# A change to a kernel

A Trainium2 kernel in raw Bass. Each change is traced through the code before it is run; then its result is given, and at the end why.

## The inputs

From the reference program:

~~~python
D_MODEL = 1024
BATCH = 1
SEQ = 256
DEPTH = 2
CTX_LEN = 256
GRID_W = 64
N_EVEN = (DEPTH + 1) // 2
N_ODD = DEPTH // 2
A_GROUPS = 4
A_GROUP_DIM = 128
A_WIDTH = A_GROUPS * A_GROUP_DIM
A_CHUNK = 128
B_HEADS = 4
B_HEAD_DIM = 128
B_WIDTH = B_HEADS * B_HEAD_DIM
B_CONV = 3
GDN_CHUNK = 64
AB_SPLITS = (A_WIDTH, 2 * A_WIDTH, 2 * A_WIDTH + 3 * B_WIDTH, 2 * A_WIDTH + 4 * B_WIDTH,
             2 * A_WIDTH + 4 * B_WIDTH + 2 * B_HEADS)
AB_IN = 2 * A_WIDTH + 4 * B_WIDTH + 4 * B_HEADS
AB_MIX = A_WIDTH + B_WIDTH
C_HEADS = 8
C_NOPE = 128
C_ROPE = 64
C_VDIM = 128
C_Q_LORA = 384
C_KV_LORA = 256
C_IN = C_Q_LORA + C_KV_LORA + C_ROPE
Q_BLOCK = 128
ROPE_THETA = 10000.0
D_FF = 2816
FFN_CONV = 3
EPS = 1e-6
DEPTH_2 = 1
HEAD_DIM = 64
MIX_WIDTH = D_MODEL
N_HEADS_A = (MIX_WIDTH // 2) // HEAD_DIM
N_HEADS_B = (MIX_WIDTH // 2) // HEAD_DIM
D_NOPE = HEAD_DIM
D_ROPE = HEAD_DIM // 2
KV_RANK = 2 * HEAD_DIM
V_DIM = HEAD_DIM
IDX_HEADS = 8
IDX_DIM = HEAD_DIM
TOPK_MAX = 256
def setup_inputs(seed=0):
    out = dict(first_inputs(seed))
    for name, value in second_inputs(seed + 1).items():
        if name != "x":
            out[name + "_2"] = value
    return out
def setup_inputs(seed=0):
    import zlib
    import numpy as np
    out = dict(_drawn_inputs(seed))
    spreads = {}
    factors = {'a_ln_g': 5.429,
     'a_ln_b': 7.828,
     'b_norm_g': 3.759,
     'mla_q_norm_g': 8.0,
     'mla_kv_norm_g': 4.925,
     'kv_norm_g_2': 8.0,
     'norm_cross_g_2': 8.0,
     'norm_mem_g_2': 8.0,
     'norm_mlp_g_2': 9.67,
     'norm_final_g_2': 7.434}
    for name, (base, spread) in spreads.items():
        noise = np.random.default_rng([zlib.crc32(name.encode()), seed]).standard_normal(out[name].shape)
        drawn = base * np.exp(spread * noise) if base else spread * noise
        out[name] = __import__('jax').numpy.asarray(drawn.astype(out[name].dtype))
    for name, factor in factors.items():
        out[name] = (out[name] * factor).astype(out[name].dtype)
    return out
~~~

## The kernel

This version passes the check below. Parts that the changes do not touch are left out, as marked.

~~~python
from contextlib import ExitStack
import concourse.bass as bass
from concourse import mybir
P = 128
D = 1024
KC = D // P
SEQ = 256
T2 = 2 * SEQ
D_FF = 2816
FC = D_FF // P
D_FF_2 = 4096
HEADS = 4
EPS = 1e-6
NEG = -1e30
TAKEN = -3e38
BLOCK_CHUNKS = 8
BLOCK = BLOCK_CHUNKS * P
COLS = [("cond", 2 * KC), ("ada_b", 96), ("norm1", 16), ("norm2", 16), ("bconv", 36), ("dt_bias", 1), ("a_log", 1),
        ("a_ln_g", 4), ("a_ln_b", 4), ("b_norm", 1), ("mla_q", 3), ("mla_kv", 2), ("fconv", 2 * 2 * FC * 3),
        ("final1", 8), ("mix", 8), ("kv2", 1), ("cross", 8), ("mem", 8), ("mlp", 8), ("final2", 8), ("eps", 1), ("one", 1)]
COL_AT = {}
_n = 0
for _name, _w in COLS:
    COL_AT[_name] = _n
    _n += _w
# ... lines 26 to 32 stand in the diff
    GDN_AT[_name] = _n
    _n += _w
NGDN = _n
# ... lines 36 to 40 left out
STAGES = [("in0", 25, 25), ("out0", 8, 8), ("up0", 44, 44), ("dn0", 24, 8), ("in1", 6, 6), ("uq", 5, 12), ("ukv_k", 2, 8),
# ... lines 42 to 63 left out
A_FIRST = 16
# ... lines 65 to 67 left out
def tables():
# ... lines 69 to 74 left out
    for d in range(2):
        for s in (1, 2, 4, 8, 16, 32):
            pair = (j // (2 * s)) == (i // (2 * s))
# ... lines 78 to 92 left out
    cm, sm = rope(np.concatenate([np.floor(t / 64)[:, None] * inv, (t % 64)[:, None] * inv], axis=1), 64)
    inv64 = (f(10000.0) ** (-np.arange(0, 64, 2, dtype=f) / f(64))).astype(f)
    inv32 = (f(10000.0) ** (-np.arange(0, 32, 2, dtype=f) / f(32))).astype(f)
    c64, s64 = rope(t[:, None] * inv64, 64)
    c32, s32 = rope(t[:, None] * inv32, 32)
    q, k = np.arange(SEQ)[:, None], np.arange(SEQ)[None, :]
    back = q - k
    count = sum(((back >= 0) & (back <= w) & (back % dil == 0)).astype(f) for w, dil in ((128, 1), (512, 4), (2048, 16)))
# ... lines 101 to 107 stand in the diff
    f = np.float32
    z = lambda *s: np.zeros(s, f)
    tr = lambda m: np.ascontiguousarray(m.T.reshape(KC, P, -1).transpose(1, 0, 2))
    def tiles(w, pad=0):
        k, m = w.shape
        b = w.reshape(k // P, P, m // P, P).transpose(2, 1, 0, 3)
        if pad:
            b = np.concatenate([b, z(b.shape[0], P, pad, P)], axis=2)
# ... lines 116 to 138 left out
    pairs = np.array([[j, FC + j] for j in range(FC)]).ravel()
# ... lines 140 to 185 left out
def count_signals():
    n = 0
    for name, nb, nt in STAGES:
        b, t = B0[name], T0[name]
        if name in ("uq", "ukv_k"):
            per = 3 if name == "uq" else 2
# ... lines 192 to 202 left out
        elif name in ("in2_v", "xv"):
# ... lines 204 to 214 left out
def two_blocks_kernel(nc, x_in, mem_in, a_head, a_stream, cond_rows, w_stream, cols, gdn_tables, late_tables, ident, ws_t, bs_row, ln_rows, w_uk, w_uv, out):
    F32, F32R = mybir.dt.float32, mybir.dt.float32r
    ALU, ACT, AX = mybir.AluOpType, mybir.ActivationFunctionType, mybir.AxisListType
    ds = bass.ds
    ctx = ExitStack()
    with ctx:
# ... lines 221 to 223 left out
        def place(name, shape, dt=F32):
            size = 4
            for s in shape[1:]:
                size *= s
            size = -(-size // 32) * 32
            t = nc.alloc_sbuf_tensor_at(name, shape, dt, offset=cursor[0])
            cursor[0] += size
            assert cursor[0] <= end, (name, cursor[0] - end)
            return t
# ... lines 233 to 237 left out
        X = place("x", [P, KC, T2])
        C = place("cols_sb", [P, NCOLS])
        MOD = place("mod", [P, 2, 6, KC, 2])
        GM = place("gains", [P, 2, 2, KC, 2])
        ID = place("ident_sb", [P, P])
        ONES = place("ones", [P, P])
        STD = place("std", [P, T2])
        SM = place("small", [P, 72])
# ... lines 246 to 249 left out
        HH = place("h_high", [P, KC, T2], F32R)
        HL = place("h_low", [P, KC, T2], F32R)
# ... lines 252 to 284 left out
        QKV = place("qkv", [P, 12, T2])
# ... lines 286 to 302 left out
        S = place("state", [P, 2, HEADS, P])
# ... lines 304 to 314 left out
        LTAB = place("late_tab", [P, NLATE])
# ... lines 316 to 329 left out
        cursor[0] = late
        PJ = place("proj", [P, 22, SEQ])
# ... lines 332 to 343 stand in the diff
        VC = place("cross_v", [P, 2, 1024])
        cursor[0] = late
# ... lines 346 to 352 left out
        cursor[0] = late_end
        WL2 = place("w_low2", [P, 2, BLOCK], F32R)
# ... lines 355 to 361 stand in the diff
            return n % 2 if late_block < 0 else (B0["in1"] % 2, 1 - B0["in1"] % 2, 2, 3)[late_block % 4]
        def slot_before(n):
# ... lines 364 to 367 left out
        def wh(n):
            return WH[:, slot(n), :] if slot(n) < 2 else WH2[:, slot(n) - 2, :]
        def wl(n):
            return WL[:, slot(n), :] if slot(n) < 2 else WL2[:, slot(n) - 2, :]
        PL = [ctx.enter_context(nc.psum_tensor(f"proj{i}", [P, 512], F32)) for i in range(2)]
        BK = [ctx.enter_context(nc.psum_tensor(f"bank{i}", [P, 512], F32)) for i in range(6)]
        MROWS = [BK[1], BK[5], PL[0], PL[1]]
        ROWS = [(BK[0], BK[1]), (PL[0], PL[1])]
        SUMS = [BK[i] for i in (0, 2, 3, 4)]
        OUT_BANKS = (PL, BK[0:2])
        def bank(i, a, b):
# ... lines 379 to 383 left out
        def ltab(name, j=0, w=SEQ):
            return LTAB[:, LATE_AT[name] + j * w:LATE_AT[name] + (j + 1) * w]
        def sem(name):
            return ctx.enter_context(nc.semaphore(name))
# ... lines 388 to 398 left out
        dve_step, act_step = sem("dve_step"), sem("act_step")
# ... lines 400 to 403 left out
        sc_w, sc_v, sc_s, sc_state = ([sem(f"{n}{d}") for d in range(2)] for n in ("scan_w", "scan_v", "scan_s", "scan_state"))
        names = ("rp_m rp_d at_s at_m at_p at_n at_t at_pt at_o at_hi at_y ol_out ol_o ix_l ix_r ix_a we_t we_ready ct_t ct_out "
# ... lines 406 to 422 stand in the diff
        ROPE2 = [(PJ[:, i, :], T0["in2"] + i, "32" if i in (4, 5, 7) else "64") for i in (10, 11, 12, 13, 8, 4, 5, 7, *range(14, 22))]
        SIDE = 16
        ROTATE_AT = {j: [r for r in (2 * j, 2 * j + 1) if r < len(ROPE2)] for j in range(SIDE)}
# ... lines 426 to 429 left out
        def q_decayed(st, q):
            tl, d = q // 2, q % 2
            at = st * SEQ + tl * P
# ... lines 433 to 448 left out
        def _(pe):
# ... lines 450 to 481 left out
            def norm_sum(name, c=0, count=1):
# ... lines 483 to 491 left out
                if count:
                    last.then_inc(n_ss, count)
# ... lines 494 to 503 left out
            for g in range(4):
                pe.wait_ge(a_first[g], 16)
                for k in range(KC):
                    at = COL_AT["cond"] + 2 * k
# ... lines 508 to 610 left out
            for st in range(2):
# ... lines 612 to 682 left out
                for k in range(4):
# ... lines 684 to 691 left out
                    for d in range(2):
                        _, q, po = chunk_place(st, k, d)
# ... lines 694 to 750 left out
            def project(name, x, width, ready=None, loops=2):
                if ready:
                    first_tiles(name, x, width, ready)
                    for s in (2, 3):
                        tile(B0[name] + s, T0[name] + s, x, width)
                with pe.Fori(1 if ready else 0, loops) as i:
                    for s in range(4):
                        tile(B0[name] + s, T0[name] + s, x, width, 4 * i)
# ... lines 759 to 808 left out
            def rotate(tiles, r0, some):
                for i in some:
# ... lines 811 to 814 left out
                    mm(BK[2 + i % 2][:, 0:SEQ], ltab("perm32" if which == "32" else "perm64", 0, P), x, start=True, stop=True).then_inc(A["rp_m"], 1)
            pe.wait_ge(late_in, 16)
            for b in range(2):
                rotate(ROPE1, 0, (2 * b, 2 * b + 1))
                moving("ukv_v", CKH, CKL, 0, (b,), 4, 1)
# ... lines 820 to 831 stand in the diff
                        pe.wait_ge(A["at_n"], ly.a0 + p + 1)
                        for k in range(ly.kt):
                            last = nc.tensor.transpose(BK[2 + p % 2][:, k * P:(k + 1) * P], PB[:, p % 3, k * P:(k + 1) * P], ID[:])
                        last.then_inc(A["at_t"], 1)
                    if a >= 3:
# ... lines 837 to 845 stand in the diff
                q, po = slice(qt * P, (qt + 1) * P), 64 * (h % 2)
                mm(o[:], MQ[:, h, q], KN[:, h, :], start=True, stop=False)
                return mm(o[:], MQ[po:po + 64, 8 + h // 2, q], KR[po:po + 64, :], start=False, stop=True)
            def mla_values(h, qt, pt):
                for k in range(4):
                    last = mm(BK[4 + h % 2][:, qt * P:(qt + 1) * P], VT[:, k, h * P:(h + 1) * P], pt[:, k, :], start=(k == 0), stop=(k == 3))
# ... lines 852 to 870 left out
            for j in range(SIDE):
# ... lines 872 to 878 left out
                if j == 2:
# ... lines 880 to 883 left out
                    for qt in range(2):
                        last = nc.tensor.transpose(BK[5][:, qt * P:(qt + 1) * P], PJ[:, 6, qt * P:(qt + 1) * P], ID[:])
                    last.then_inc(A["ct_t"], 1)
                if j in INDEX_AT:
                    pe.wait_ge(A["rp_d"], len(ROPE1) + 5)
                    for c in range(4 * (j - INDEX_AT[0]), 4 * (j - INDEX_AT[0]) + 4):
                        qt, h = c // 8, c % 8
# ... lines 891 to 897 stand in the diff
                    for h in (2 * (j - LATENT_AT[0]), 2 * (j - LATENT_AT[0]) + 1):
                        po = 64 * (h % 2)
                        if h >= 2:
                            pe.wait_ge(A["ql_out"], h - 1)
                        mm(BK[2 + h % 2][:, 0:SEQ], WUK[po:po + 64, h // 2, :], PJ[po:po + 64, h // 2, :], start=True, stop=True).then_inc(A["ql_m"], 1)
            pe.wait_ge(A["rp_d"], len(ROPE1) + len(ROPE2))
            pe.wait_ge(tile_out, T0["out2"] + 2)
            pe.wait_ge(A["ix_r"], 16)
            pe.wait_ge(A["ql_out"], 8)
# ... lines 907 to 939 stand in the diff
            def cross_scores(h, qt, o):
                q = slice(qt * P, (qt + 1) * P)
                mm(o[:, 0:SEQ], QC[:, 2 * h, q], KCR[:, 2 * h, :], start=True, stop=False)
                return mm(o[:, 0:SEQ], QC[:, 2 * h + 1, q], KCR[:, 2 * h + 1, :], start=False, stop=True)
            def cross_values(h, qt, pt):
                o = BK[4 + h % 2][:, 0:512].rearrange("p (c q) -> p c q", c=2)
                for c in range(2):
                    for k in range(2):
# ... lines 948 to 954 stand in the diff
                for m in range(2):
                    t = T0["dn2"] + m
                    free_bank(t, 2 * i)
                    for k in range(32):
                        n, w = B0["dn2"] + 4 * m + k // 8, slice(k % 8 * P, (k % 8 + 1) * P)
# ... lines 960 to 970 left out
        def _(sp):
# ... lines 972 to 980 left out
            for g in range(4):
                m = slice(4 * g, 4 * g + 4)
                sp.dma_start(A16[:, m, :], a_head[m].rearrange("m p n -> p m n")).then_inc(a_first[g], 16)
                if g == 0:
                    sp.dma_start(X[:], x_in).then_inc(x_ready, 16)
# ... lines 986 to 1023 left out
            for k in range(0, KC, 4):
                sp.wait_ge(n_xn, NORM_C0["final2"] + k + 4)
                sp.dma_start(out[:, k:k + 4, :], X[:, k:k + 4, LAT]).then_inc(out_done, 16)
            sp.wait_ge(out_done, 32)
        @block.gpsimd
        def _(pool):
# ... lines 1030 to 1047 left out
            for st in range(2):
# ... lines 1049 to 1058 left out
                for k, (lev, q) in enumerate(LEVELS):
# ... lines 1060 to 1066 left out
                    mask = gtab("lev", 6 * (q % 2) + lev).unsqueeze(1).to_broadcast([P, HEADS, P])
# ... lines 1068 to 1103 left out
        MODF = MOD[:].rearrange("p a b c d -> p (a b c d)")
# ... lines 1105 to 1123 left out
        def _(act):
            f = nc.scalar.activation
            steps = [0]
            def link(ins):
                steps[0] += 1
                ins.then_inc(act_step, 1)
                act.wait_ge(act_step, steps[0])
# ... lines 1131 to 1259 left out
            def values(st, k):
                for tl, at in enumerate(TURNS[st]):
                    if k - at in (1, 2):
                        y, d = 2 * st + tl, k - at - 1
                        act.wait_ge(G["gv_t"], y + 1)
                        for h in range(HEADS):
                            last = f(VB[:, 2 * tl + d, h, :], PL[0][:, h * P:(h + 1) * P], ACT.Identity, scale=GTOK[:, y, 32 + 4 * d + h:33 + 4 * d + h])
                        last.then_inc(G["gv_vb"], 1)
# ... lines 1268 to 1326 left out
            def up(layer, ah, width):
# ... lines 1328 to 1337 left out
                def high(p, i):
                    act.wait_ge(act_done, FC * layer + p + 1 + 2 * i)
                    f(ahf[:, ds(p * width + 2 * width * i, width)], A32[:, 0:width], ACT.Copy).then_inc(act_hi, 1)
# ... lines 1341 to 1364 left out
            def project(name, evac, loops=2):
                with act.Fori(0, loops) as i:
                    for s in range(4):
                        split(B0[name] + s + lead(name), 4 * i)
                        evac(s, i)
            def copy_to(name, flat, width):
                def evac(s, i):
                    done(T0[name] + s, 4 * i)
                    f(flat[:, ds(s * width + 4 * width * i, width)], PL[(T0[name] + s) % 2][:, 0:width], ACT.Copy).then_inc(tile_out, 1)
# ... lines 1374 to 1377 left out
            for m, o in enumerate([CQ[:, 0, :], CQ[:, 1, :], CQ[:, 2, :], CKV[:, 0, :], CKV[:, 1, :], KR[:]]):
                split(B0["in1"] + m + lead("in1"))
                done(T0["in1"] + m)
                f(o, PL[(T0["in1"] + m) % 2][:, 0:o.shape[1]], ACT.Copy).then_inc(tile_out, 1)
# ... lines 1382 to 1393 left out
            def walk(name, place_of, beside=None):
                nb, nt = next((b, t) for s, b, t in STAGES if s == name)
                events = [(DONE_BLOCK[B0[name] + b], 0, b) for b in range(nb)] + [(DONE_TILE[T0[name] + t], 1, t) for t in range(nt)]
                for _, is_tile, j in sorted(events):
                    if is_tile:
                        o = place_of(j)
                        done(T0[name] + j)
                        f(o, PL[(T0[name] + j) % 2][:, 0:o.shape[1]], ACT.Copy).then_inc(tile_out, 1)
# ... lines 1402 to 1416 left out
            def attend(ly, out_bank, out_chunks):
                for a in range(ly.steps):
                    w = ly.kt * P
                    if a < ly.n:
                        r = a % 3
# ... lines 1422 to 1452 stand in the diff
            residuals("dn1", 3, "final1")
            act.wait_ge(n_ss, NORM_I["mix"] + 2)
            for t in range(2):
                last = f(STD[:, t:t + 1], SUMS[t][:, 0:1], ACT.Sqrt, scale=1.0 / D, bias=col("eps"))
            last.then_inc(n_root, 1)
            act.wait_ge(n_std, NORM_I["mix"] + 1)
            f(STD[:, 2:4], STD[:, 16:18], ACT.Sqrt, scale=1.0 / D, bias=col("eps")).then_inc(n_root, 1)
            norm_high("mix")
            project("in2", copy_to("in2", PJF, SEQ), 5)
            for m in (20, 21):
                split(B0["in2"] + m + lead("in2"))
                done(T0["in2"] + m)
                f(PJ[:, m, :], PL[(T0["in2"] + m) % 2][:, 0:SEQ], ACT.Copy).then_inc(tile_out, 1)
            walk("in2_v", lambda m: VBK[:, m, :])
            norm("kv2", lambda k: (tile_out, T0["in2"] + 9))
            for j in range(SIDE):
                if j < 8:
                    split(B0["xk"] + j + lead("xk"))
                    done(T0["xk"] + j)
                    f(KCR[:, j, :], PL[(T0["xk"] + j) % 2][:, 0:SEQ], ACT.Copy).then_inc(tile_out, 1)
                else:
                    split(B0["xv"] + j - 8 + lead("xv"))
                    if j % 4 == 3:
                        for m in (2 * (j // 12), 2 * (j // 12) + 1):
                            t = T0["xv"] + m
                            done(t)
                            f(VC[:, m % 2, m // 2 * 512:(m // 2 + 1) * 512], PL[t % 2][:], ACT.Copy).then_inc(tile_out, 1)
                if j == 2:
                    act.wait_ge(A["ct_t"], 1)
                    f(CTK[:], BK[5][:, 0:SEQ].rearrange("p (k c) -> p k c", k=2), ACT.Copy).then_inc(A["ct_out"], 1)
                if j in INDEX_AT:
                    for c in range(4 * (j - INDEX_AT[0]), 4 * (j - INDEX_AT[0]) + 4):
# ... lines 1485 to 1497 stand in the diff
            residuals("xo", 1, "mlp")
            AHF2 = AH2[:].rearrange("p a b -> p (a b)")
            with act.Fori(0, 8) as i:
                for s in range(4):
# ... lines 1502 to 1505 left out
                    f(C1[:, s % 2, 0:SEQ], PL[t % 2][:, 0:SEQ], ACT.Relu).then_inc(tile_out, 1)
# ... lines 1507 to 1510 left out
        def _(dve):
            v = nc.vector
            steps = [0]
            def link(ins):
                steps[0] += 1
                ins.then_inc(dve_step, 1)
                dve.wait_ge(dve_step, steps[0])
            def low(n, off=0):
# ... lines 1519 to 1521 left out
                v.tensor_tensor(wl(n), RAW[:, n % 4, :], wh(n), ALU.subtract).then_inc(w_low, 1)
            def modulation(first, n, b=None):
                bias = C[:, COL_AT["ada_b"] + first:COL_AT["ada_b"] + first + n].unsqueeze(2).to_broadcast([P, n, 2])
# ... lines 1525 to 1527 left out
            def gains(layer, which):
                at = COL_AT["norm1" if which == 0 else "norm2"] + KC * layer
                g = C[:, at:at + KC].unsqueeze(2).to_broadcast([P, KC, 2])
                return v.scalar_tensor_tensor(GM[:, layer, which, :, :], MOD[:, layer, 3 * which + 1, :, :], 1.0, g, ALU.add, ALU.mult)
            def norm_factor(name):
# ... lines 1533 to 1535 left out
                v.reciprocal(STD[:, 8:8 + nt], STD[:, 0:nt]).then_inc(n_std, 1)
            def norm(name):
# ... lines 1538 to 1552 left out
                for k in range(nch):
                    src = norm_src(name, k)
                    o = TMP[:, k, 0:width] if name in SPLIT else src
                    if name in MODULATED:
                        for x, s in streams(name):
                            ins = v.scalar_tensor_tensor(o[:, x], src[:, x], GM[:, layer, part // 3, k, s:s + 1], BK[0][:, x], ALU.mult, ALU.mult)
                    else:
                        gain = {"cq": "mla_q", "ckv": "mla_kv"}.get(name, name)
                        ins = v.scalar_tensor_tensor(o, src, col(gain, k), BK[0][:, 0:width], ALU.mult, ALU.mult)
                    ins.then_inc(n_xn, 1)
# ... lines 1563 to 1566 left out
            def two_norms():
# ... lines 1568 to 1579 left out
                for k in range(KC + 1):
                    if k < KC:
                        v.scalar_tensor_tensor(TMP[:, k, CTX], X[:, k, LAT], gain[:, k:k + 1], BK[0][:, CTX], ALU.mult, ALU.mult).then_inc(n_xn, 1)
                    if k:
                        dve.wait_ge(n_hi, NORM_S0["mix"] + k)
                        v.tensor_tensor(norm_dst("mix", k - 1, 1), TMP[:, k - 1, CTX], norm_dst("mix", k - 1, 0), ALU.subtract).then_inc(n_lo, 1)
# ... lines 1586 to 1592 left out
            def add(name, m, gate, width, it=0, per=0):
# ... lines 1594 to 1614 left out
            def mod_tile(j, cond, products, off=0):
                dve.wait_ge(a_landed[j % 2], 16 * (j // 2 + 1) + 8 * off)
                w = AR[:, j % 2, :]
                for s, o in enumerate((products[:], w)):
                    if s == 0:
                        dve.wait_ge(m_acc, 2 * j + 1 + 2 * off)
                    v.scalar_tensor_tensor(o, w, 1.0, cond[:, s, :], ALU.mult, ALU.mult,
                                           accum_out=MODF[:, ds(2 * (A_FIRST + j) + s + 2 * off, 1)]).then_inc(m_acc, 1)
# ... lines 1623 to 1714 left out
            for st in range(2):
# ... lines 1716 to 1766 left out
                for k in range(4):
                    n = 4 * st + k
                    for d in range(2):
                        _, q, po = chunk_place(st, k, d)
# ... lines 1771 to 1798 left out
            def project(name, width=None, gate=None, loops=2):
                with dve.Fori(0, loops) as i:
                    for s in range(4):
                        if width:
                            add(name, s, gate, width, i, 4)
                        low(B0[name] + s + lead(name), 4 * i)
            def up(layer, ah, al, width):
# ... lines 1806 to 1816 left out
                def low_part(p, i):
                    dve.wait_ge(act_hi, FC * layer + p + 1 + 2 * i)
                    o = ds(p * width + 2 * width * i, width)
                    v.tensor_tensor(alf[:, o], A32[:, 0:width], ahf[:, o], ALU.subtract).then_inc(act_lo, 1)
# ... lines 1821 to 1890 left out
            def rotate(tiles, r0, some):
                for i in some:
# ... lines 1893 to 1895 left out
                    v.tensor_tensor(RT[:, i % 2, :], BK[2 + i % 2][:, 0:SEQ], ltab(sin), ALU.mult)
                    link(v.tensor_tensor(x, x, ltab(cos), ALU.mult))
                    v.tensor_tensor(x, x, RT[:, i % 2, :], ALU.add).then_inc(A["rp_d"], 1)
            dve.wait_ge(late_in, 16)
# ... lines 1900 to 1929 stand in the diff
            up(1, AH1, AL1, SEQ)
            down(1, SEQ)
            two_norms()
            project("in2", loops=5)
            for k in range(KC):
                x = X[:, k, LAT]
                v.scalar_tensor_tensor(x, x, col("final1", k), BK[0][:, LAT], ALU.mult, ALU.mult).then_inc(n_xn, 1)
# ... lines 1937 to 1940 left out
            causal = LTAB[:, LATE_AT["causal"]:LATE_AT["causal"] + 2 * SEQ].rearrange("p (t k) -> p t k", t=2)
            for j in range(SIDE):
                low((B0["xk"] + j if j < 8 else B0["xv"] + j - 8) + lead("xk"))
                rotate(ROPE2, len(ROPE1), ROTATE_AT[j])
                if j == 2:
                    dve.wait_ge(A["we_t"], 1)
                    v.tensor_scalar(WE[:], BK[4][:, 0:16].rearrange("p (t h) -> p t h", t=2), 8 ** -0.5 * 64 ** -0.5, None, ALU.mult).then_inc(A["we_ready"], 1)
                    dve.wait_ge(A["we_ready"], 1)
                if j in INDEX_AT:
                    for c in range(4 * (j - INDEX_AT[0]), 4 * (j - INDEX_AT[0]) + 4):
                        qt, h = c // 8, c % 8
# ... lines 1952 to 1974 stand in the diff
            attend(CRS, lambda e: BK[4 + e % 2][:, 0:512].rearrange("p (c q) -> p c q", c=2), lambda h, e: h[:, 2 * e:2 * e + 2, LAT])
            project("xo", SEQ)
            norm("mlp")
            ahf, alf = AH2[:].rearrange("p a b -> p (a b)"), AL2[:].rearrange("p a b -> p (a b)")
            with dve.Fori(0, 8) as i:
                for s in range(4):
# ... lines 1981 to 1987 left out
                    v.tensor_tensor(alf[:, o], A32[:, half], ahf[:, o], ALU.subtract).then_inc(act_lo, 1)
# ... lines 1989 to 2010 left out
~~~

## The check

Each version is built for the chip and then run in the instruction-level simulator with its race detector on. The run must end, and the outputs must be finite and agree with the reference within bounds. A version can fail by a data race, a semaphore race, a deadlock, NaN or inf, wrong values, a read of memory that it has not written, or a refusal by the build. The simulator fills memory that was never written with NaN and refuses most reads of bytes that still belong to an earlier tile.

## Change 1, to the kernel above

~~~diff
--- before.py
+++ after.py
@@ -26,7 +26,7 @@
 NCOLS = _n
 GDN_TABLES = [("cum", 2 * P), ("blk", P), ("neg", 2 * P), ("lev", 12 * P)]
 LATE_TABLES = [("perm64", P), ("perm32", P), ("cm", SEQ), ("sm", SEQ), ("c64", SEQ), ("s64", SEQ), ("c32", SEQ),
-               ("s32", SEQ), ("causal", 2 * SEQ), ("dneg", 2 * SEQ), ("dcnt", 2 * SEQ)]
+               ("s32", SEQ), ("causal", 2 * SEQ), ("dneg", 2 * SEQ)]
 GDN_AT, LATE_AT = {}, {}
 _n = 0
 for _name, _w in GDN_TABLES:
@@ -101,7 +101,7 @@
     def rows(m):
         return m.reshape(2, P, SEQ).transpose(1, 0, 2).reshape(P, 2 * SEQ).astype(f)
     late = np.concatenate([perm(64), perm(32), cm, sm, c64, s64, c32, s32, rows(np.where(back >= 0, 0, NEG)),
-                           rows(np.where(count > 0, 0, NEG)), rows(count)], axis=1).astype(f)
+                           rows(np.where(count > 0, np.log(np.maximum(count, 1)), NEG))], axis=1).astype(f)
     return gdn, late
 def lay_out(a):
     import numpy as np
@@ -332,12 +332,13 @@
         VBK = place("dil_v", [P, 2, 512])
         CTK = place("c_tok", [P, 2, P])
         QL = place("q_lat", [P, 8, SEQ])
-        OL = place("o_lat", [P, 2, SEQ])
+        OL = place("o_lat", [P, 2, 2, SEQ])
         IX = place("index", [P, 2, SEQ])
         RL = place("relu", [P, 2, SEQ])
         AM = place("top_mask", [P, 2, SEQ])
         WE = place("w_eff", [P, 2, 8])
         M8 = place("max8", [P, 2, 8])
+        SA = place("pair_small", [P, 4, 3, 2])
         WUK = place("w_uk_sb", [P, 4, P])
         WUV = place("w_uv_sb", [P, 8, 64])
         KCR = place("cross_k", [P, 8, SEQ])
@@ -355,7 +356,7 @@
         cursor[0] = tmp_at
         PB = place("probs", [P, 3, T2])
         PT = place("probs_t", [P, 2, 4, P])
-        SX = place("scores", [P, 2, SEQ])
+        SX = place("scores", [P, 2, 2, SEQ])
         RT = place("rot", [P, 2, SEQ])
         def slot(n):
             late_block = n - B0["in1"]
@@ -406,17 +407,22 @@
                  "ql_m ql_out").split()
         A = {n: sem(n) for n in names}
         class Layer:
-            def __init__(self, name, heads, key_tiles, per_group, a0, e0, masked, scale):
+            def __init__(self, name, heads, key_tiles, per_group, a0, e0, scale):
                 self.name, self.heads, self.kt, self.per, self.a0, self.e0 = name, heads, key_tiles, per_group, a0, e0
-                self.n, self.masked, self.scale = 2 * heads, masked, scale
-                self.groups = self.n // per_group
-                self.banks = BK[0:2] if masked else [BK[0], BK[1], PL[0]]
-                self.lag = per_group + (5 if name == "dsa" else 3)
+                self.n, self.scale = 2 * heads, scale
+                self.banks = [BK[0], BK[1], PL[0]]
+                self.lag = per_group + 3
                 self.steps = self.n - per_group + self.lag + 1
-        MLA = Layer("mla", 8, 4, 2, 0, 0, False, 192 ** -0.5)
-        DSA = Layer("dsa", 8, 2, 4, 16, 8, True, 96 ** -0.5)
-        DIL = Layer("dil", 8, 2, 4, 32, 12, True, 64 ** -0.5)
-        CRS = Layer("cross", 4, 2, 2, 48, 16, False, 256 ** -0.5)
+        class PairLayer:
+            def __init__(self, name, a0, e0, scale):
+                self.name, self.a0, self.e0, self.scale = name, a0, e0, scale
+                self.n, self.per, self.lag = 8, 4, 9 if name == "dsa" else 7
+                self.steps = self.n - self.per + self.lag + 1
+                self.pairs = [(0, 4), (1, 5), (2, 6), (3, 7)] if name == "dsa" else [(0, 2), (1, 3), (4, 6), (5, 7)]
+        MLA = Layer("mla", 8, 4, 2, 0, 0, 192 ** -0.5)
+        DSA = PairLayer("dsa", 16, 8, 96 ** -0.5)
+        DIL = PairLayer("dil", 24, 10, 64 ** -0.5)
+        CRS = Layer("cross", 4, 2, 2, 32, 12, 256 ** -0.5)
         LAT = slice(SEQ, T2)
         CTX = slice(0, SEQ)
         ROPE1 = [(MQ[:, 8 + i, :], T0["uq"] + 8 + i, "m") for i in range(4)] + [(KR[:, LAT], T0["in1"] + 5, "m")]
@@ -820,12 +826,12 @@
             rotate(ROPE1, 0, (4,))
             pe.wait_ge(A["rp_d"], len(ROPE1))
             pe.wait_ge(tile_out, T0["out1"] + 2)
-            def attend(ly, scores, values, extra=None):
+            def attend(ly, scores, values):
                 nb = len(ly.banks)
                 for a in range(ly.n + 3):
                     if a < ly.n:
                         if ly.a0 or a >= nb:
-                            pe.wait_ge(A["at_m" if ly.masked else "at_p"], ly.a0 + max(0, a - nb + 1))
+                            pe.wait_ge(A["at_p"], ly.a0 + max(0, a - nb + 1))
                         scores(a // 2, a % 2, ly.banks[a % nb]).then_inc(A["at_s"], 1)
                     if 2 <= a < ly.n + 2:
                         p = a - 2
@@ -837,9 +843,37 @@
                         p = a - 3
                         pe.wait_ge(A["at_pt"], ly.a0 + p + 1)
                         e = p // ly.per
-                        if ly is not DSA and p % ly.per == 0 and ly.e0 + e >= 2:
+                        if p % ly.per == 0 and ly.e0 + e >= 2:
                             pe.wait_ge(A["at_y"], ly.e0 + e - 1)
                         values(p // 2, p % 2, PT[:, p % 2, :, :]).then_inc(A["at_o"], 1)
+            def attend_pairs(ly, scores, values, extra=None):
+                for a in range(ly.n + 3):
+                    if a < ly.n:
+                        pe.wait_ge(A["at_m"], ly.a0 + max(0, a - 1))
+                        for i in range(2):
+                            last = scores(ly.pairs[a // 2][i], a % 2, BK[a % 2][:, i * SEQ:i * SEQ + (1 + a % 2) * P])
+                        last.then_inc(A["at_s"], 1)
+                    if 2 <= a < ly.n + 2:
+                        p = a - 2
+                        nk = 1 + p % 2
+                        pe.wait_ge(A["at_n"], ly.a0 + p + 1)
+                        for i in range(2):
+                            for k in range(nk):
+                                at = i * SEQ + k * P
+                                last = nc.tensor.transpose(BK[2 + p % 2][:, (i * nk + k) * P:(i * nk + k + 1) * P], PB[:, p % 3, at:at + P], ID[:])
+                        last.then_inc(A["at_t"], 1)
+                    if a >= 3:
+                        p = a - 3
+                        e, nk = p // 2, 1 + p % 2
+                        pe.wait_ge(A["at_pt"], ly.a0 + p + 1)
+                        if ly is DSA:
+                            if p % 2 == 0 and e >= 2:
+                                pe.wait_ge(A["ol_out"], e - 1)
+                        elif p % 4 == 0:
+                            pe.wait_ge(A["at_y"], ly.e0 + p // 4 - 1)
+                        for i in range(2):
+                            last = values(ly.pairs[e][i], p % 2, PT[:, p % 2, i * nk:(i + 1) * nk, :], nk)
+                        last.then_inc(A["at_o"], 1)
                         if extra:
                             extra(p)
             def mla_scores(h, qt, o):
@@ -891,7 +925,7 @@
                         po = 64 * (h % 2)
                         if c >= 2:
                             pe.wait_ge(A["ix_r"], c - 1)
-                        mm(BK[c % 2][:, 0:SEQ], PJ[po:po + 64, 10 + h // 2, qt * P:(qt + 1) * P], PJ[po:po + 64, 8, :], start=True, stop=True).then_inc(A["ix_l"], 1)
+                        mm(BK[c % 2][:, 0:(1 + qt) * P], PJ[po:po + 64, 10 + h // 2, qt * P:(qt + 1) * P], PJ[po:po + 64, 8, 0:(1 + qt) * P], start=True, stop=True).then_inc(A["ix_l"], 1)
                 if j in LATENT_AT:
                     pe.wait_ge(uk_in, 32)
                     pe.wait_ge(A["rp_d"], len(ROPE1) + len(ROPE2))
@@ -907,33 +941,32 @@
             pe.wait_ge(A["ct_out"], 1)
             pe.wait_ge(A["we_ready"], 1)
             def dsa_scores(h, qt, o):
-                q, po = slice(qt * P, (qt + 1) * P), 32 * (h % 4)
-                mm(o[:, 0:SEQ], QL[:, h, q], PJ[:, 6, :], start=True, stop=False)
-                return mm(o[:, 0:SEQ], PJ[po:po + 32, 4 + h // 4, q], PJ[po:po + 32, 7, :], start=False, stop=True)
-            def dsa_values(h, qt, pt):
-                if qt == 0 and h >= 2:
-                    pe.wait_ge(A["ol_out"], h - 1)
-                for k in range(2):
-                    last = mm(BK[4 + h % 2][:, qt * P:(qt + 1) * P], CTK[:, k, :], pt[:, k, :], start=(k == 0), stop=(k == 1))
+                q, po, k = slice(qt * P, (qt + 1) * P), 32 * (h % 4), slice(0, (1 + qt) * P)
+                mm(o, QL[:, h, q], PJ[:, 6, k], start=True, stop=False)
+                return mm(o, PJ[po:po + 32, 4 + h // 4, q], PJ[po:po + 32, 7, k], start=False, stop=True)
+            def dsa_values(h, qt, pt, nk):
+                at = h // 4 * SEQ + qt * P
+                for k in range(nk):
+                    last = mm(BK[4 + h % 2][:, at:at + P], CTK[:, k, :], pt[:, k, :], start=(k == 0), stop=(k == nk - 1))
                 return last
-            def dsa_out(h):
-                pair, po = h // 2, 64 * (h % 2)
-                pe.wait_ge(A["ol_out"], h + 1)
-                if h % 2 == 0 and pair >= 2:
-                    pe.wait_ge(A["at_y"], DSA.e0 + pair - 1)
-                mm(PL[pair % 2][po:po + 64, 0:SEQ], WUV[:, h, :], OL[:, h % 2, :], start=True, stop=True).then_inc(A["ol_o"], 1)
-            attend(DSA, dsa_scores, dsa_values, lambda p: dsa_out((p - 3) // 2) if p % 2 and p >= 3 else None)
-            dsa_out(7)
+            def dsa_out(pair):
+                pe.wait_ge(A["ol_out"], pair + 1)
+                po = 64 * (pair % 2)
+                for i in range(2):
+                    last = mm(PL[pair // 2][po:po + 64, i * SEQ:(i + 1) * SEQ], WUV[:, DSA.pairs[pair][i], :], OL[:, pair % 2, i, :], start=True, stop=True)
+                last.then_inc(A["ol_o"], 1)
+            attend_pairs(DSA, dsa_scores, dsa_values, lambda p: dsa_out((p - 3) // 2) if p % 2 and p >= 3 else None)
+            dsa_out(3)
             def dil_scores(h, qt, o):
                 q, po = slice(qt * P, (qt + 1) * P), 64 * (h % 2)
-                return mm(o[:, 0:SEQ], PJ[po:po + 64, 14 + h // 2, q], PJ[po:po + 64, 18 + h // 2, :], start=True, stop=True)
-            def dil_values(h, qt, pt):
-                po = 64 * (h % 2)
-                for k in range(2):
-                    last = mm(BK[4 + h // 2 % 2][po:po + 64, qt * P:(qt + 1) * P], VBK[:, k, h * 64:(h + 1) * 64], pt[:, k, :], start=(k == 0), stop=(k == 1))
+                return mm(o, PJ[po:po + 64, 14 + h // 2, q], PJ[po:po + 64, 18 + h // 2, 0:(1 + qt) * P], start=True, stop=True)
+            def dil_values(h, qt, pt, nk):
+                po, at = 64 * (h % 2), h // 2 % 2 * SEQ + qt * P
+                for k in range(nk):
+                    last = mm(BK[4 + h // 4][po:po + 64, at:at + P], VBK[:, k, h * 64:(h + 1) * 64], pt[:, k, :], start=(k == 0), stop=(k == nk - 1))
                 return last
-            attend(DIL, dil_scores, dil_values)
-            project("out2", LAT, SEQ, lambda k: (A["at_y"], 8 + k + 1))
+            attend_pairs(DIL, dil_scores, dil_values)
+            project("out2", LAT, SEQ, lambda k: (A["at_y"], DSA.e0 + k % 2 + 1 if k < 4 else DIL.e0 + k // 2 - 1))
             norm("cross")
             project("xq", LAT, SEQ, h_ready("cross"))
             pe.wait_ge(tile_out, T0["xo"] + 2)
@@ -948,7 +981,7 @@
                         last = mm(o[:, c, qt * P:(qt + 1) * P], VC[:, k, h * 256 + c * P:h * 256 + (c + 1) * P], pt[:, k, :], start=(k == 0), stop=(k == 1))
                 return last
             attend(CRS, cross_scores, cross_values)
-            project("xo", LAT, SEQ, lambda k: (A["at_y"], 16 + k // 2 + 1))
+            project("xo", LAT, SEQ, lambda k: (A["at_y"], CRS.e0 + k // 2 + 1))
             norm("mlp")
             project("up2", LAT, SEQ, h_ready("mlp"), 8)
             def down2(i):
@@ -1422,31 +1455,45 @@
                         act.wait_ge(A["at_m"], ly.a0 + a + 1)
                         if ly.a0 + a >= 3:
                             act.wait_ge(A["at_t"], ly.a0 + max(0, a - 2))
-                        src = SX[:, a % 2, :] if ly.masked else ly.banks[a % 3][:, 0:w]
-                        scale = 1.0 if ly.masked else ly.scale
-                        if ly is DIL:
-                            f(PB[:, r, 0:w], src, ACT.Exp, scale=scale, bias=SM[:, 20 + r:21 + r]).then_inc(A["at_p"], 1)
-                        else:
-                            f(PB[:, r, 0:w], src, ACT.Exp, scale=scale, bias=SM[:, 20 + r:21 + r], accum_out=SM[:, 24 + r:25 + r]).then_inc(A["at_p"], 1)
+                        f(PB[:, r, 0:w], ly.banks[r][:, 0:w], ACT.Exp, scale=ly.scale, bias=SM[:, 20 + r:21 + r], accum_out=SM[:, 24 + r:25 + r]).then_inc(A["at_p"], 1)
                     if 2 <= a < ly.n + 2:
                         p = a - 2
                         act.wait_ge(A["at_t"], ly.a0 + p + 1)
                         if ly.a0 + p >= 2:
                             act.wait_ge(A["at_o"], ly.a0 + p - 1)
                         f(PT[:, p % 2, 0:ly.kt, :], BK[2 + p % 2][:, 0:w].rearrange("p (k q) -> p k q", k=ly.kt), ACT.Copy).then_inc(A["at_pt"], 1)
-                    if ly is DSA and a >= 5 and a % 2 == 1 and (a - 5) // 2 < 8:
-                        h = (a - 5) // 2
-                        act.wait_ge(A["at_o"], ly.a0 + 2 * h + 2)
-                        if h >= 2:
-                            act.wait_ge(A["ol_o"], h - 1)
-                        f(OL[:, h % 2, :], BK[4 + h % 2][:, 0:SEQ], ACT.Copy).then_inc(A["ol_out"], 1)
+                    if a >= ly.lag and (a - ly.lag) % ly.per == 0:
+                        e = (a - ly.lag) // ly.per
+                        act.wait_ge(A["at_o"], ly.a0 + ly.per * (e + 1))
+                        f(out_chunks(HH, e), out_bank(e), ACT.Copy).then_inc(A["at_hi"], 1)
+            def attend_pairs(ly, out_bank, out_chunk):
+                for a in range(ly.steps):
+                    if a < ly.n:
+                        r, w = a % 3, (1 + a % 2) * P
+                        act.wait_ge(A["at_m"], ly.a0 + a + 1)
+                        act.wait_ge(A["at_t"], ly.a0 + max(0, a - 2))
+                        for i in range(2):
+                            last = f(PB[:, r, i * SEQ:i * SEQ + w], SX[:, a % 2, i, 0:w], ACT.Exp, bias=SA[:, 1, r, i:i + 1], accum_out=SA[:, 2, r, i:i + 1])
+                        last.then_inc(A["at_p"], 1)
+                    if 2 <= a < ly.n + 2:
+                        p = a - 2
+                        nk = 1 + p % 2
+                        act.wait_ge(A["at_t"], ly.a0 + p + 1)
+                        act.wait_ge(A["at_o"], ly.a0 + p - 1)
+                        f(PT[:, p % 2, 0:2 * nk, :], BK[2 + p % 2][:, 0:2 * nk * P].rearrange("p (k q) -> p k q", k=2 * nk), ACT.Copy).then_inc(A["at_pt"], 1)
+                    if ly is DSA and a >= 5 and a % 2 == 1 and (a - 5) // 2 < 4:
+                        e = (a - 5) // 2
+                        act.wait_ge(A["at_o"], ly.a0 + 2 * e + 2)
+                        if e >= 2:
+                            act.wait_ge(A["ol_o"], e - 1)
+                        f(OL[:, e % 2, :, :], BK[4 + e % 2][:, 0:T2].rearrange("p (i q) -> p i q", i=2), ACT.Copy).then_inc(A["ol_out"], 1)
                     if a >= ly.lag and (a - ly.lag) % ly.per == 0:
                         e = (a - ly.lag) // ly.per
                         if ly is DSA:
                             act.wait_ge(A["ol_o"], 2 * e + 2)
                         else:
-                            act.wait_ge(A["at_o"], ly.a0 + ly.per * (e + 1))
-                        f(out_chunks(HH, e), out_bank(e), ACT.Copy).then_inc(A["at_hi"], 1)
+                            act.wait_ge(A["at_o"], ly.a0 + 4 * e + 4)
+                        f(out_chunk(HH, e), out_bank(e), ACT.Copy).then_inc(A["at_hi"], 1)
             attend(MLA, lambda e: BK[4 + e % 2][:, 0:SEQ], lambda h, e: h[:, e, LAT])
             residuals("out1", 1, "n2_1")
             up(1, AH1, SEQ)
@@ -1485,13 +1532,14 @@
                         act.wait_ge(A["ix_l"], c + 1)
                         if c >= 2:
                             act.wait_ge(A["ix_a"], c - 1)
-                        f(RL[:, c % 2, :], BK[c % 2][:, 0:SEQ], ACT.Relu).then_inc(A["ix_r"], 1)
+                        w = (1 + c // 8) * P
+                        f(RL[:, c % 2, 0:w], BK[c % 2][:, 0:w], ACT.Relu).then_inc(A["ix_r"], 1)
                 if j in LATENT_AT:
                     for h in (2 * (j - LATENT_AT[0]), 2 * (j - LATENT_AT[0]) + 1):
                         act.wait_ge(A["ql_m"], h + 1)
                         f(QL[:, h, :], BK[2 + h % 2][:, 0:SEQ], ACT.Copy).then_inc(A["ql_out"], 1)
-            attend(DSA, lambda e: PL[e % 2][:, 0:SEQ], lambda h, e: h[:, e, LAT])
-            attend(DIL, lambda e: BK[4 + e % 2][:, 0:SEQ], lambda h, e: h[:, 4 + e, LAT])
+            attend_pairs(DSA, lambda e: PL[e][:].rearrange("p (c q) -> p c q", c=2), lambda h, e: h[:, e:e + 3:2, LAT])
+            attend_pairs(DIL, lambda e: BK[4 + e][:].rearrange("p (c q) -> p c q", c=2), lambda h, e: h[:, 4 + 2 * e:6 + 2 * e, LAT])
             residuals("out2", 1, "cross")
             project("xq", copy_to("xq", QCF, SEQ))
             attend(CRS, lambda e: BK[4 + e % 2][:, 0:512].rearrange("p (c q) -> p c q", c=2), lambda h, e: h[:, 2 * e:2 * e + 2, LAT])
@@ -1900,30 +1948,44 @@
             dve.wait_ge(n_lo, NORM_S0["mem"] + KC)
             rotate(ROPE1, 0, range(len(ROPE1)))
             rest("ukv_v")
-            def attend(ly, out_bank, out_chunks, mask=None):
+            def attend(ly, out_bank, out_chunks):
                 for a in range(ly.steps):
                     w = ly.kt * P
                     if a < ly.n:
                         r = a % 3
-                        src = ly.banks[a % len(ly.banks)][:, 0:w]
                         dve.wait_ge(A["at_s"], ly.a0 + a + 1)
-                        if ly.masked:
-                            link(v.scalar_tensor_tensor(SX[:, a % 2, :], src, ly.scale, mask(a % 2), ALU.mult, ALU.add))
-                            src = SX[:, a % 2, :]
-                        link(v.tensor_reduce(SM[:, 16 + r:17 + r], src, AX.X, ALU.max))
-                        v.tensor_scalar(SM[:, 20 + r:21 + r], SM[:, 16 + r:17 + r], -1.0 if ly.masked else -ly.scale, None, ALU.mult).then_inc(A["at_m"], 1)
+                        link(v.tensor_reduce(SM[:, 16 + r:17 + r], ly.banks[r][:, 0:w], AX.X, ALU.max))
+                        v.tensor_scalar(SM[:, 20 + r:21 + r], SM[:, 16 + r:17 + r], -ly.scale, None, ALU.mult).then_inc(A["at_m"], 1)
                     if 1 <= a <= ly.n:
                         p = a - 1
                         r = p % 3
                         dve.wait_ge(A["at_p"], ly.a0 + p + 1)
-                        if ly is DIL:
-                            link(v.scalar_tensor_tensor(PB[:, r, 0:w], PB[:, r, 0:w], 1.0, ltab("dcnt", p % 2), ALU.mult, ALU.mult, accum_out=SM[:, 24 + r:25 + r]))
                         link(v.reciprocal(SM[:, 28 + r:29 + r], SM[:, 24 + r:25 + r]))
                         v.tensor_scalar(PB[:, r, 0:w], PB[:, r, 0:w], SM[:, 28 + r:29 + r], None, ALU.mult).then_inc(A["at_n"], 1)
                     if a >= ly.lag and (a - ly.lag) % ly.per == 0:
                         e = (a - ly.lag) // ly.per
                         dve.wait_ge(A["at_hi"], ly.e0 + e + 1)
                         v.tensor_tensor(out_chunks(HL, e), out_bank(e), out_chunks(HH, e), ALU.subtract).then_inc(A["at_y"], 1)
+            def attend_pairs(ly, out_bank, out_chunk, mask):
+                for a in range(ly.steps):
+                    if a < ly.n:
+                        r, w = a % 3, (1 + a % 2) * P
+                        sx = SX[:, a % 2, :, 0:w]
+                        dve.wait_ge(A["at_s"], ly.a0 + a + 1)
+                        link(v.scalar_tensor_tensor(sx, BK[a % 2][:].rearrange("p (i k) -> p i k", i=2)[:, :, 0:w], ly.scale, mask(a % 2)[:, 0:w].unsqueeze(1).to_broadcast([P, 2, w]), ALU.mult, ALU.add))
+                        link(v.tensor_reduce(SA[:, 0, r, :], sx, AX.X, ALU.max))
+                        v.tensor_scalar(SA[:, 1, r, :], SA[:, 0, r, :], -1.0, None, ALU.mult).then_inc(A["at_m"], 1)
+                    if 1 <= a <= ly.n:
+                        p = a - 1
+                        r, w = p % 3, (1 + p % 2) * P
+                        dve.wait_ge(A["at_p"], ly.a0 + p + 1)
+                        link(v.reciprocal(SA[:, 3, r, :], SA[:, 2, r, :]))
+                        pb = PB[:, r, :].rearrange("p (i k) -> p i k", i=2)[:, :, 0:w]
+                        v.tensor_tensor(pb, pb, SA[:, 3, r, :].unsqueeze(2).to_broadcast([P, 2, w]), ALU.mult).then_inc(A["at_n"], 1)
+                    if a >= ly.lag and (a - ly.lag) % ly.per == 0:
+                        e = (a - ly.lag) // ly.per
+                        dve.wait_ge(A["at_hi"], ly.e0 + e + 1)
+                        v.tensor_tensor(out_chunk(HL, e), out_bank(e), out_chunk(HH, e), ALU.subtract).then_inc(A["at_y"], 1)
             attend(MLA, lambda e: BK[4 + e % 2][:, 0:SEQ], lambda h, e: h[:, e, LAT])
             project("out1", SEQ, 8)
             norm("n2_1")
@@ -1952,23 +2014,30 @@
                         dve.wait_ge(A["ix_r"], c + 1)
                         if c:
                             dve.wait_ge(A["ix_a"], c)
+                        ix, rl = IX[:, qt, 0:(1 + qt) * P], RL[:, c % 2, 0:(1 + qt) * P]
                         if h == 0:
-                            ins = v.tensor_scalar(IX[:, qt, :], RL[:, c % 2, :], WE[:, qt, h:h + 1], None, ALU.mult)
+                            ins = v.tensor_scalar(ix, rl, WE[:, qt, h:h + 1], None, ALU.mult)
                         else:
-                            ins = v.scalar_tensor_tensor(IX[:, qt, :], RL[:, c % 2, :], WE[:, qt, h:h + 1], IX[:, qt, :], ALU.mult, ALU.add)
+                            ins = v.scalar_tensor_tensor(ix, rl, WE[:, qt, h:h + 1], ix, ALU.mult, ALU.add)
                         ins.then_inc(A["ix_a"], 1)
                 if j == TOP_AT[0]:
                     dve.wait_ge(A["ix_a"], 16)
-                    link(v.tensor_tensor(IX[:], IX[:], causal, ALU.add))
+                    for qt in range(2):
+                        ins = v.tensor_tensor(IX[:, qt, 0:(1 + qt) * P], IX[:, qt, 0:(1 + qt) * P], causal[:, qt, 0:(1 + qt) * P], ALU.add)
+                    link(ins)
                 if j in TOP_AT:
-                    v.max(M8[:, 0, :], IX[:, 0, :])
+                    v.max(M8[:, 0, :], IX[:, 0, 0:P])
                     link(v.max(M8[:, 1, :], IX[:, 1, :]))
-                    v.match_replace(IX[:, 0, :], M8[:, 0, :], IX[:, 0, :], TAKEN)
+                    v.match_replace(IX[:, 0, 0:P], M8[:, 0, :], IX[:, 0, 0:P], TAKEN)
                     link(v.match_replace(IX[:, 1, :], M8[:, 1, :], IX[:, 1, :], TAKEN))
-            link(v.tensor_scalar(AM[:], IX[:], -2e38, NEG, ALU.is_gt, ALU.mult))
-            link(v.tensor_tensor(AM[:], AM[:], causal, ALU.add))
-            attend(DSA, lambda e: PL[e % 2][:, 0:SEQ], lambda h, e: h[:, e, LAT], lambda qt: AM[:, qt, :])
-            attend(DIL, lambda e: BK[4 + e % 2][:, 0:SEQ], lambda h, e: h[:, 4 + e, LAT], lambda qt: ltab("dneg", qt))
+            for qt in range(2):
+                ins = v.tensor_scalar(AM[:, qt, 0:(1 + qt) * P], IX[:, qt, 0:(1 + qt) * P], -2e38, NEG, ALU.is_gt, ALU.mult)
+            link(ins)
+            for qt in range(2):
+                ins = v.tensor_tensor(AM[:, qt, 0:(1 + qt) * P], AM[:, qt, 0:(1 + qt) * P], causal[:, qt, 0:(1 + qt) * P], ALU.add)
+            link(ins)
+            attend_pairs(DSA, lambda e: PL[e][:].rearrange("p (c q) -> p c q", c=2), lambda h, e: h[:, e:e + 3:2, LAT], lambda qt: AM[:, qt, :])
+            attend_pairs(DIL, lambda e: BK[4 + e][:].rearrange("p (c q) -> p c q", c=2), lambda h, e: h[:, 4 + 2 * e:6 + 2 * e, LAT], lambda qt: ltab("dneg", qt))
             project("out2", SEQ)
             norm("cross")
             project("xq")
~~~

### Trace

1. Hunks in order.
- Tables: `dcnt` is dropped; `dneg` holds `log(count)` or NEG.
- SBUF: `OL` becomes [P,2,2,SEQ], new `SA` [P,4,3,2], `SX` becomes [P,2,2,SEQ].
- Classes: new `PairLayer` (n=8, per=4); DSA a0=16, e0=8; DIL a0=24, e0=10; CRS a0=32, e0=12.
- PE: `attend` loses masking, `attend_pairs` is new; index matmuls narrow to (1+qt)·128; `dsa_*`, `dil_*` use BK[0..5], PL[0..1]; new ready counts on `at_y`.
- ACT: new `attend_pairs` (PB, PT, OL, SA, HH); Relu narrowed.
- DVE: new `attend_pairs` (SX, SA, PB, HL); IX, AM, top-k narrowed.

2. Do the counts agree? MLA gives 16 on `at_s/m/p/n/t/pt/o`, DSA 8 (to 24), DIL 8 (to 32), matching a0. Output steps: DSA steps = 8−4+9+1 = 14, fires at a=9, 13; DIL steps 12, fires at a=7, 11. `at_hi`/`at_y` run 8→10→12, matching e0. `ol_out` fires at a=5,7,9,11 (4); `ol_o` comes from p=3,5,7 giving `dsa_out(0..2)`, plus `dsa_out(3)`: 4. All counts are reachable.

3. Does the first trip of a layer clash with the last layer? PE waits `at_m >= a0 + max(0,a-1)`. DSA a=2 needs 17, posted after the linked DVE read of BK[0] at a=0. DIL a=0 needs 24, after DVE read BK[1] in DSA a=7. CRS a=0,1,2 wait `at_p >= 32`; CRS follows the `out2` and `xq` projections, so the banks are free by then.

4. Row tiles in one bank? The Trainium skill, "PSUM — Partial Sum Buffer", states that TensorE writes from different row tiles into one bank and quadrant collide. DSA pair (h, h+4): `po = 32 * (h % 4)` is equal for both heads. The sequence in BK[a%2] is full K=128 matmul, 32-row matmul at po, full, 32-row at po. Full then 32-row stood in the passing code; the two 32-row matmuls share one tile. DIL pairs (0,2), (1,3): `po = 64 * (h % 2)` equal within a pair. No two different row tiles of one tiling mode meet in a bank within a step. `dsa_out` and `dil_values` differ only in output partitions (column tiles), which that page allows.

5. Do two groups in one bank spoil each other? The same page says a first matmul clears the bank's written bits, not its data. Each group (i=0 start, accumulate, stop; then i=1) is closed before the next starts. In `dsa_values` qt=0 is one matmul, qt=1 two consecutive ones. No group is open across another start, so the sums stand.

6. SX reuse. DVE writes SX[:, a%2] at step a; ACT reads it at step a−2. DVE step a−1 waited `at_p >= a0 + (a-2) + 1`, posted on the last Exp of that step. Across layers, DSA step 8 waited `at_p >= 24`. For a=0: SX[:,0,:,0:128] written, Exp reads 0:128. For a=1: 0:256. Only written columns are read.

7. PB and SA. ACT writes PB[:, r] after `at_t >= a0 + a − 2`, the transposes of p=a−3, which followed `at_n` and hence the linked reciprocal reading SA[:,2,r]. SA[:,1,r] is rewritten at a+3 after `at_p` of a+1. Boundary: DIL a=0 writes r=0 after `at_t >= 24`; a=1, 2 wait 24 too, covering every DSA reader (p=7 used r=1). SA[:,0..3] are each written before first read: reduce, scalar, accum_out, reciprocal. The two Exp write disjoint columns, i·256.. and SA index i.

8. Transposes and PT. p=0: nk=1, BK[2] columns 0:256 from PB 0:128 and 256:384; ACT copies 0:256 into PT[:,0,0:2]; `values` reads PT[:,0,i:i+1]. p=1: nk=2, BK[3] 0:512, PT[:,1,0:4], read 2i:2i+2. BK[2+p%2] is rewritten at PE step p+2, after step p+1 waited `at_pt >= a0+p−1`, the copy of p−2. At DIL p=0 the last DSA step waited `at_pt >= 24`. PT rewrite waits `at_o >= a0+p−1`. Ordered.

9. DSA values and OL. Pair e = (e, e+4) goes to BK[4+e%2], columns h//4·256 + qt·128; all 512 are filled after p=2e+1. ACT waits `at_o >= a0+2e+2` and copies to OL[:, e%2]. PE overwrites at p=4 (e=2) after `ol_out >= 1`, p=6 after `>= 2`. OL rewrite waits `ol_o >= e−1`. DIL p=0 writes BK[4] after `dsa_out(3)` waited `ol_out >= 4`.

10. `dsa_out` layout. Pair 0: PL[0][0:64], heads 0, 4; pair 1: PL[0][64:128], heads 1, 5; pairs 2, 3 fill PL[1]. PL[0] holds chunks 0 and 2, PL[1] chunks 1 and 3; `h[:, e:e + 3:2, LAT]` gives 0,2 and 1,3. ACT waits `ol_o >= 2e+2`; DVE reads the bank after `at_hi`, so the two never overlap. Each PL bank is written once, so the removed `at_y` wait is not needed.

11. DIL values. e=0 heads 0,2: BK[4][0:64], columns 0.. and 256..; e=1 heads 1,3: partitions 64:128; e=2,3 in BK[5]. Chunks 4,5 then 6,7 match `4 + 2*e:6 + 2*e`. ACT waits `at_o >= a0+4e+4`. The PE waits `at_y >= 9` (p=0), `10` (p=4) are met by the DSA outputs.

12. Deadlock? DSA PE p=4 (a=7) needs `ol_out >= 1`, ACT a=5, needing `at_o >= 18`, PE a=4. `extra(7)` needs `ol_out >= 3`, ACT a=9 with `at_o >= 22`. ACT a=9 then waits `ol_o >= 2` (PE a=8), a=11 `ol_o >= 2`, a=13 `ol_o >= 4`. PE's DIL a=2 waits `at_m >= 25`, needing DVE past DSA a=13 and `at_hi >= 10`; `dsa_out(3)` was issued earlier. No cycle.

13. Ready counts for `out2`. k=0,2 → 9; k=1,3 → 10; k=4,5 → 10+2−1 = 11; k=6,7 → 12. Each matches the step writing that chunk. k=0 with 9 leaves PL[1] to consider: `at_y >= 10` was already waited at DIL p=4, so both PL banks are read out. `xo` uses 12+k//2+1.

14. Values. exp(s + log count) equals count·exp(s), so the accumulator gives the old sum up to the shift by the row maximum, which the reciprocal cancels. For qt=0 keys 128..255 were causally masked. IX, RL, AM are written and read on 0:(1+qt)·128 alike; `mask(a % 2)[:, 0:w]` stays inside. Could top-k take NEG entries differently? `TOP_AT` is left out; the causal entries, at most 128, all remain, and the causal add masks the rest.

15. Space and legality. The `late` region grows 2048 + 96 bytes while LTAB shrinks 2048; SX grows 2048 from `tmp_at`, moving RT. The size of TMP and what follows it are left out, so neither total can be formed. DVE ops take one PSUM input each; broadcasts use forms present elsewhere.

16. Weighing. No fault follows from the printed lines. The riskiest new access is PE rewriting BK[4+e%2] in DSA, closed by `pe.wait_ge(A["ol_out"], e - 1)`; next is the four-matmul sequence in one score bank. The open risks are the grown SX overlapping a live neighbour and the space assertion. The version should pass.

Verdict before the run: it passes the check (chance of passing: 66 in 100).

### Result

The version passed the check. It also gave the right result on a Trainium2 chip.

## Why change 1 passed

A near version failed with a data race:

~~~text
PsumBankConflict: PSUM bank conflict (core 0): DVE READ(bank01) and the earlier PE WRITE(bank01) both use PSUM bank 2, partitions 0-31, and nothing orders them: the earlier instruction is PE instruction #6812 and engine DVE is only synchronized with PE instructions through #6811.
Prior Instruction I-5094 :  PE Matmult wait:S[at_m]>=16 out=[dt.float32@bank01_set+256:[[1024, 128], [1, 256]]] in=[dt.float32@proj_123_set+1536:[[5632, 128], [1, 256]], dt.float32@q_lat_126_set+128:[[2048, 128], [1, 128]]] start_tensor_calc=True stop_tensor_calc=False tile_size=(128, 128) tile_position=(0, 0) 
[cut]
~~~

From that version to this one (the hunks that bear on the fault; 9 others are left out):

~~~diff
--- before.py
+++ after.py
@@ -372,6 +372,5 @@
             return WL[:, slot(n), :] if slot(n) < 2 else WL2[:, slot(n) - 2, :]
         PL = [ctx.enter_context(nc.psum_tensor(f"proj{i}", [P, 512], F32)) for i in range(2)]
-        BK01 = ctx.enter_context(nc.psum_tensor("bank01", [P, 2, 512], F32))
-        BK = [BK01[:, 0, :], BK01[:, 1, :]] + [ctx.enter_context(nc.psum_tensor(f"bank{i}", [P, 512], F32)) for i in range(2, 6)]
+        BK = [ctx.enter_context(nc.psum_tensor(f"bank{i}", [P, 512], F32)) for i in range(6)]
         MROWS = [BK[1], BK[5], PL[0], PL[1]]
         ROWS = [(BK[0], BK[1]), (PL[0], PL[1])]
@@ -853,5 +852,5 @@
                         pe.wait_ge(A["at_m"], ly.a0 + max(0, a - 1))
                         for i in range(2):
-                            last = scores(2 * (a // 2) + i, a % 2, BK01[:, i, a % 2 * SEQ:a % 2 * SEQ + (1 + a % 2) * P])
+                            last = scores(ly.pairs[a // 2][i], a % 2, BK[a % 2][:, i * SEQ:i * SEQ + (1 + a % 2) * P])
                         last.then_inc(A["at_s"], 1)
                     if 2 <= a < ly.n + 2:
@@ -1975,5 +1973,5 @@
                         sx = SX[:, a % 2, :, 0:w]
                         dve.wait_ge(A["at_s"], ly.a0 + a + 1)
-                        link(v.scalar_tensor_tensor(sx, BK01[:, :, a % 2 * SEQ:a % 2 * SEQ + w], ly.scale, mask(a % 2)[:, 0:w].unsqueeze(1).to_broadcast([P, 2, w]), ALU.mult, ALU.add))
+                        link(v.scalar_tensor_tensor(sx, BK[a % 2][:].rearrange("p (i k) -> p i k", i=2)[:, :, 0:w], ly.scale, mask(a % 2)[:, 0:w].unsqueeze(1).to_broadcast([P, 2, w]), ALU.mult, ALU.add))
                         link(v.tensor_reduce(SA[:, 0, r, :], sx, AX.X, ALU.max))
                         v.tensor_scalar(SA[:, 1, r, :], SA[:, 0, r, :], -1.0, None, ALU.mult).then_inc(A["at_m"], 1)
~~~

The easiest place to break was the score banks. The rule comes from the Trainium skill, "PSUM — Partial Sum Buffer": two engines on one bank and quadrant collide even at disjoint columns. The message agrees.

PE runs one step ahead of DVE. `pe.wait_ge(A["at_m"], ly.a0 + max(0, a - 1))` orders step a only after DVE's read of step a−2, so steps a−1 and a need different banks. `BK[a % 2][:, i * SEQ:i * SEQ + (1 + a % 2) * P]` gives that: the step picks the bank, the head picks the columns. The kernel before the change also alternated `BK[0:2]` by step under the same wait.

The near version swapped the roles. In `BK01[:, i, a % 2 * SEQ:...]` the head picks the bank, so every step writes both banks. At DSA a=1 the wait is 16 + 0 = 16, already met. The message shows that matmul: `at_m>=16`, output `bank01_set+256` with 256 columns, inputs `proj_123_set+1536` (`PJ[:, 6]`, 6·256) and `q_lat_126_set+128` (head 0, qt=1). DVE is synchronized only through #6811, just before it, so the read is likely step a=0's `BK01[:, :, 0:128]`.

With two heads in one bank, `ly.pairs` keeps `po` equal within a pair; no run of a version without that is shown here.

The trace in hindsight. Step 3 decided it: DSA a=2 waits for 17, after DVE's read of BK[0]. It skipped a=1, which is safe because it writes the other bank, and step 16 ranked `ol_out` above this access.

Step 10 is false in "Each PL bank is written once": each takes four matmuls from two `dsa_out` calls. Each region is written once, before ACT's read, so the conclusion stands.

Step 14's "all remain" was a guess with `TOP_AT` left out; step 15 rested on left-out layout lines. The result settles the space assertion. The simulator found no clash from the grown `SX`, and the chip run gave right values.

To carry over. When one PSUM buffer is shared among heads and pipeline steps and the PE wait reaches back two steps, check that the step parity selects the bank and not merely the columns. Run the second trip by hand, where the wait is already met.
